# Final output stores moved to the sync queue, and a deeper centre/scale pipeline in the last layer norm

A Trainium2 kernel in raw Bass, reviewed for correctness before it was run.

## The reference

~~~python
import math
import jax
import jax.numpy as jnp
from jax import lax
import numpy as np
D_MODEL = 1024
BATCH = 1
SEQ = 256
DEPTH = 2
GRID_W = 64
CTX_LEN = 256
N_EVEN = (DEPTH + 1) // 2
N_ODD = DEPTH // 2
N_MOD = 9
DEEPNORM_ALPHA = (2.0 * DEPTH) ** 0.25
DEEPNORM_BETA = (8.0 * DEPTH) ** -0.25
LN_EPS = 1e-5
RMS_EPS = 1e-6
MACARON_WEIGHT = 0.5
FFN_HIDDEN = ((8 * D_MODEL // 3 + 255) // 256) * 256
HYENA_WIDTH = D_MODEL // 2
HYENA_ORDER = 2
HYENA_FILTERS = HYENA_ORDER - 1
HYENA_PROJ = (HYENA_ORDER + 1) * HYENA_WIDTH
HYENA_BANDS = 16
HYENA_EMB = 1 + 2 * HYENA_BANDS
HYENA_FILTER_HIDDEN = 64
HYENA_FAST_DECAY = 0.3
HYENA_SLOW_DECAY = 1.5
HYENA_TARGET = 1e-2
GLA_WIDTH = D_MODEL - HYENA_WIDTH
GLA_HEADS = 4
GLA_DV = GLA_WIDTH // GLA_HEADS
GLA_DK = GLA_DV // 2
GLA_QK = GLA_HEADS * GLA_DK
GLA_RANK = 16
GLA_TAU = 16.0
GLA_CHUNK = 64
EVEN_SIZES = (HYENA_PROJ, GLA_QK, GLA_QK, GLA_WIDTH, GLA_WIDTH, GLA_RANK, GLA_RANK)
EVEN_IN = HYENA_PROJ + 2 * GLA_QK + 2 * GLA_WIDTH + 2 * GLA_RANK
ATTN_HEAD_DIM = 128
ATTN_Q_HEADS = D_MODEL // ATTN_HEAD_DIM
ATTN_KV_HEADS = 2
ATTN_GROUP = ATTN_Q_HEADS // ATTN_KV_HEADS
ATTN_BLOCK = 128
ATTN_Q_WIDTH = ATTN_Q_HEADS * ATTN_HEAD_DIM
ATTN_KV_WIDTH = ATTN_KV_HEADS * ATTN_HEAD_DIM
ODD_IN = ATTN_Q_WIDTH + 2 * ATTN_KV_WIDTH
ROPE_THETA = 10000.0
ROPE_AXIS_PAIRS = ATTN_HEAD_DIM // 4
kernel_name = 'hybrid_hyena_gla_gqa_diffusion_trunk'
def layer_norm(x, g, b):
    xf = x.astype(jnp.float32)
    mu = jnp.mean(xf, -1, keepdims=True)
    var = jnp.mean(jnp.square(xf - mu), -1, keepdims=True)
    return ((xf - mu) * lax.rsqrt(var + LN_EPS) * g + b).astype(x.dtype)
def rms_norm(x, g):
    xf = x.astype(jnp.float32)
    return (xf * lax.rsqrt(jnp.mean(xf * xf, -1, keepdims=True) + RMS_EPS) * g).astype(x.dtype)
def mod_input(z, mm, slot):
    return z * (1.0 + mm[:, 3 * slot + 1]) + mm[:, 3 * slot]
def gated_post_norm(z, y, mm, slot, g, b):
    return layer_norm(DEEPNORM_ALPHA * z + mm[:, 3 * slot + 2] * y, g, b)
def swiglu(h, w1, w2):
    gate, up = jnp.split(h @ w1, 2, axis=-1)
    return (jax.nn.silu(gate) * up) @ w2
def ffn_sublayer(z, mm, slot, w1, w2, g, b):
    y = MACARON_WEIGHT * swiglu(mod_input(z, mm, slot), w1, w2)
    return gated_post_norm(z, y, mm, slot, g, b)
def split_sizes(t, sizes):
    idx, acc = [], 0
    for s in sizes[:-1]:
        acc += s
        idx.append(acc)
    return jnp.split(t, idx, axis=-1)
def short_conv3(u, w, b):
    up = jnp.pad(u, ((0, 0), (1, 1), (0, 0)))
    return up[:, :-2] * w[0] + up[:, 1:-1] * w[1] + up[:, 2:] * w[2] + b
def hyena_filter_spectrum(length, w1, b1, fr1, w2, b2, fr2, w3, b3):
    f32 = jnp.float32
    n = jnp.arange(length, dtype=f32)[:, None]
    t = jnp.linspace(0.0, 1.0, length, dtype=f32)[:, None]
    bands = jnp.linspace(1e-4, HYENA_BANDS - 1, HYENA_BANDS, dtype=f32)[None, :]
    ang = 2.0 * math.pi * n * bands / length
    feats = jnp.concatenate([t, jnp.cos(ang), -jnp.sin(ang)], axis=-1)
    h = jnp.sin(fr1.astype(f32) * (feats @ w1.astype(f32) + b1.astype(f32)))
    h = jnp.sin(fr2.astype(f32) * (h @ w2.astype(f32) + b2.astype(f32)))
    h = (h @ w3.astype(f32) + b3.astype(f32)).reshape(length, HYENA_FILTERS, 2, HYENA_WIDTH)
    max_decay = math.log(HYENA_TARGET) / HYENA_FAST_DECAY
    min_decay = math.log(HYENA_TARGET) / HYENA_SLOW_DECAY
    deltas = jnp.abs(jnp.linspace(min_decay, max_decay, HYENA_WIDTH, dtype=f32))
    h = h * jnp.exp(-t[:, :, None, None] * deltas)
    h_fwd, h_bwd = h[:, :, 0], h[:, :, 1]
    k = jnp.concatenate([h_fwd, jnp.zeros_like(h_fwd[:1]), jnp.flip(h_bwd[1:], axis=0)], axis=0)
    k = k * lax.rsqrt(jnp.sum(jnp.square(k), axis=0, keepdims=True) + 1e-6)
    return jnp.fft.rfft(k, axis=0)
def fft_long_conv(z, k_hat, skip):
    L = z.shape[1]
    z_hat = jnp.fft.rfft(z.astype(jnp.float32), n=2 * L, axis=1)
    y = jnp.fft.irfft(z_hat * k_hat, n=2 * L, axis=1)[:, :L]
    return (y + z.astype(jnp.float32) * skip).astype(z.dtype)
def hyena_mix(u, k_hat, conv_w, conv_b, skip):
    parts = jnp.split(short_conv3(u, conv_w, conv_b), HYENA_ORDER + 1, axis=-1)
    z = parts[0]
    for n in range(HYENA_FILTERS):
        z = fft_long_conv(z * parts[n + 1], k_hat[:, n], skip[n])
    return z * parts[HYENA_ORDER]
def gla_chunked(q, k, v, log_a, s0):
    f32 = jnp.float32
    Bn, L, H, _ = q.shape
    n = L // GLA_CHUNK
    def chunks(t):
        return t.reshape(Bn, n, GLA_CHUNK, H, t.shape[-1]).astype(f32)
    qc, kc, vc, gc = chunks(q), chunks(k), chunks(v), chunks(log_a)
    b = jnp.cumsum(gc, axis=2)
    b_last = b[:, :, -1:]
    q_in = qc * jnp.exp(b)
    k_in = kc * jnp.exp(-b)
    k_st = kc * jnp.exp(b_last - b)
    mask = jnp.tril(jnp.ones((GLA_CHUNK, GLA_CHUNK), dtype=bool))
    att = jnp.where(mask, jnp.einsum('bnchd,bnshd->bnhcs', q_in, k_in), 0.0)
    o_intra = jnp.einsum('bnhcs,bnshe->bnche', att, vc)
    ds = jnp.einsum('bnchd,bnche->nbhde', k_st, vc)
    decay = jnp.moveaxis(jnp.exp(b_last[:, :, 0]), 1, 0)
    def step(s, inp):
        dec, d = inp
        return dec[..., None] * s + d, s
    s_final, s_before = lax.scan(step, s0.astype(f32), (decay, ds))
    o_inter = jnp.einsum('bnchd,nbhde->bnche', q_in, s_before)
    o = (o_intra + o_inter).reshape(Bn, L, H, v.shape[-1])
    return o.astype(v.dtype), s_final
def gla_reverse(q, k, v, log_a, s0):
    o, s = gla_chunked(jnp.flip(q, 1), jnp.flip(k, 1), jnp.flip(v, 1), jnp.flip(log_a, 1), s0)
    return jnp.flip(o, 1), s
def even_mixer(a, ac, w_in, w_out, conv_w, conv_b, f_w1, f_b1, f_fr1, f_w2, f_b2, f_fr2, f_w3, f_b3,
               skip, gate_up, gate_b, norm_g, need_ctx):
    def project(z):
        Bn, L = z.shape[:2]
        hy, q, k, v, g, af, ab = split_sizes(z @ w_in, EVEN_SIZES)
        def heads(t, d):
            return t.reshape(Bn, L, GLA_HEADS, d)
        def log_gate(lo, j):
            return heads(jax.nn.log_sigmoid((lo @ gate_up[j] + gate_b[j]).astype(jnp.float32)) / GLA_TAU, GLA_DK)
        return (hy, heads(q, GLA_DK) * GLA_DK ** -0.5, heads(k, GLA_DK), heads(v, GLA_DV), g,
                log_gate(af, 0), log_gate(ab, 1))
    def hyena(hy):
        k_hat = hyena_filter_spectrum(hy.shape[1], f_w1, f_b1, f_fr1, f_w2, f_b2, f_fr2, f_w3, f_b3)
        return hyena_mix(hy, k_hat, conv_w, conv_b, skip)
    def gla_merge(o, g):
        Bn, L = g.shape[:2]
        return rms_norm(o, norm_g).reshape(Bn, L, GLA_WIDTH) * jax.nn.silu(g)
    hy, q, k, v, g, lf, lb = project(a)
    hyc, qc, kc, vc, gc, lfc, lbc = project(ac)
    s0 = jnp.zeros((ac.shape[0], GLA_HEADS, GLA_DK, GLA_DV), jnp.float32)
    oc_f, sc_f = gla_chunked(qc, kc, vc, lfc, s0)
    oc_b, sc_b = gla_reverse(qc, kc, vc, lbc, s0)
    o_f, _ = gla_chunked(q, k, v, lf, sc_f)
    o_b, _ = gla_reverse(q, k, v, lb, sc_b)
    y = jnp.concatenate([hyena(hy), gla_merge(o_f + o_b, g)], axis=-1) @ w_out
    yc = jnp.concatenate([hyena(hyc), gla_merge(oc_f + oc_b, gc)], axis=-1) @ w_out if need_ctx else None
    return y, yc
def rope_axis(x, ang):
    c = jnp.cos(ang)[None, :, None, :]
    s = jnp.sin(ang)[None, :, None, :]
    x1, x2 = jnp.split(x.astype(jnp.float32), 2, axis=-1)
    return jnp.concatenate([x1 * c - x2 * s, x2 * c + x1 * s], axis=-1)
def rope_2d(x, ang_r, ang_c):
    xr, xc = jnp.split(x, 2, axis=-1)
    return jnp.concatenate([rope_axis(xr, ang_r), rope_axis(xc, ang_c)], axis=-1).astype(x.dtype)
def gqa_attend(q, k, v):
    Bn, Lq = q.shape[:2]
    qg = q.reshape(Bn, Lq, ATTN_KV_HEADS, ATTN_GROUP, ATTN_HEAD_DIM)
    s = jnp.einsum('bqkgd,bskd->bkgqs', qg, k, preferred_element_type=jnp.float32) * ATTN_HEAD_DIM ** -0.5
    p = jax.nn.softmax(s, axis=-1).astype(v.dtype)
    o = jnp.einsum('bkgqs,bskd->bqkgd', p, v)
    return o.reshape(Bn, Lq, ATTN_Q_WIDTH)
def odd_mixer(a, ac, w_in, w_out, q_norm, k_norm, ang_r, ang_c, need_ctx):
    def project(z):
        Bn, L = z.shape[:2]
        q, k, v = jnp.split(z @ w_in, [ATTN_Q_WIDTH, ATTN_Q_WIDTH + ATTN_KV_WIDTH], axis=-1)
        q = rms_norm(q.reshape(Bn, L, ATTN_Q_HEADS, ATTN_HEAD_DIM), q_norm)
        k = rms_norm(k.reshape(Bn, L, ATTN_KV_HEADS, ATTN_HEAD_DIM), k_norm)
        return q, k, v.reshape(Bn, L, ATTN_KV_HEADS, ATTN_HEAD_DIM)
    q, k, v = project(a)
    q, k = rope_2d(q, ang_r, ang_c), rope_2d(k, ang_r, ang_c)
    qc, kc, vc = project(ac)
    k_all = jnp.concatenate([k, kc], axis=1)
    v_all = jnp.concatenate([v, vc], axis=1)
    Bn, S = a.shape[:2]
    q_blocks = q.reshape(Bn, S // ATTN_BLOCK, ATTN_BLOCK, ATTN_Q_HEADS, ATTN_HEAD_DIM).swapaxes(0, 1)
    o = lax.map(lambda qb: gqa_attend(qb, k_all, v_all), q_blocks)
    y = o.swapaxes(0, 1).reshape(Bn, S, ATTN_Q_WIDTH) @ w_out
    yc = gqa_attend(qc, kc, vc) @ w_out if need_ctx else None
    return y, yc
def setup_inputs(seed: int = 0) -> dict:
    key = jax.random.key(seed)
    ks = iter(jax.random.split(key, 48))
    f32 = jnp.float32
    D = D_MODEL
    def nrm(shape, scale):
        return scale * jax.random.normal(next(ks), shape, f32)
    return {
        'x': nrm((BATCH, SEQ, D), 1.0),
        'c': nrm((BATCH, D), 1.0),
        'ctx': nrm((BATCH, CTX_LEN, D), 1.0),
        'c_ctx': nrm((D,), 1.0),
        'ada_w': nrm((DEPTH, D, N_MOD * D), D ** -0.5),
        'ada_b': nrm((DEPTH, N_MOD * D), 0.02),
        'ln_g': 1.0 + nrm((DEPTH, 3, D), 0.02),
        'ln_b': nrm((DEPTH, 3, D), 0.02),
        'ffn_w1': nrm((DEPTH, 2, D, 2 * FFN_HIDDEN), D ** -0.5),
        'ffn_w2': nrm((DEPTH, 2, FFN_HIDDEN, D), DEEPNORM_BETA * FFN_HIDDEN ** -0.5),
        'even_w_in': nrm((N_EVEN, D, EVEN_IN), D ** -0.5),
        'even_w_out': nrm((N_EVEN, D, D), DEEPNORM_BETA * D ** -0.5),
        'hyena_conv_w': nrm((N_EVEN, 3, HYENA_PROJ), 3 ** -0.5),
        'hyena_conv_b': nrm((N_EVEN, HYENA_PROJ), 0.02),
        'hyena_f_w1': nrm((N_EVEN, HYENA_EMB, HYENA_FILTER_HIDDEN), HYENA_EMB ** -0.5),
        'hyena_f_b1': nrm((N_EVEN, HYENA_FILTER_HIDDEN), 0.1),
        'hyena_f_fr1': 1.0 + nrm((N_EVEN, HYENA_FILTER_HIDDEN), 0.1),
        'hyena_f_w2': nrm((N_EVEN, HYENA_FILTER_HIDDEN, HYENA_FILTER_HIDDEN), HYENA_FILTER_HIDDEN ** -0.5),
        'hyena_f_b2': nrm((N_EVEN, HYENA_FILTER_HIDDEN), 0.1),
        'hyena_f_fr2': 1.0 + nrm((N_EVEN, HYENA_FILTER_HIDDEN), 0.1),
        'hyena_f_w3': nrm((N_EVEN, HYENA_FILTER_HIDDEN, HYENA_FILTERS * 2 * HYENA_WIDTH), HYENA_FILTER_HIDDEN ** -0.5),
        'hyena_f_b3': nrm((N_EVEN, HYENA_FILTERS * 2 * HYENA_WIDTH), 0.02),
        'hyena_skip': nrm((N_EVEN, HYENA_FILTERS, HYENA_WIDTH), 0.1),
        'gla_gate_up': nrm((N_EVEN, 2, GLA_RANK, GLA_QK), GLA_RANK ** -0.5),
        'gla_gate_b': nrm((N_EVEN, 2, GLA_QK), 0.1),
        'gla_norm_g': 1.0 + nrm((N_EVEN, GLA_DV), 0.02),
        'attn_w_in': nrm((N_ODD, D, ODD_IN), D ** -0.5),
        'attn_w_out': nrm((N_ODD, D, D), DEEPNORM_BETA * D ** -0.5),
        'attn_q_norm': 1.0 + nrm((N_ODD, ATTN_HEAD_DIM), 0.02),
        'attn_k_norm': 1.0 + nrm((N_ODD, ATTN_HEAD_DIM), 0.02),
    }
def reference(x, c, ctx, c_ctx, ada_w, ada_b, ln_g, ln_b, ffn_w1, ffn_w2, even_w_in, even_w_out,
              hyena_conv_w, hyena_conv_b, hyena_f_w1, hyena_f_b1, hyena_f_fr1, hyena_f_w2, hyena_f_b2,
              hyena_f_fr2, hyena_f_w3, hyena_f_b3, hyena_skip, gla_gate_up, gla_gate_b, gla_norm_g,
              attn_w_in, attn_w_out, attn_q_norm, attn_k_norm):
    f32 = jnp.float32
    Bn, S = x.shape[:2]
    rows = S // GRID_W
    row = jnp.repeat(jnp.arange(rows, dtype=f32), GRID_W)
    col = jnp.tile(jnp.arange(GRID_W, dtype=f32), rows)
    inv_freq = ROPE_THETA ** (-jnp.arange(ROPE_AXIS_PAIRS, dtype=f32) / ROPE_AXIS_PAIRS)
    ang_r = row[:, None] * inv_freq
    ang_c = col[:, None] * inv_freq
    sc = jax.nn.silu(c)
    sc_ctx = jax.nn.silu(c_ctx)
    h, hc = x, ctx
    for i in range(DEPTH):
        need_ctx = i < DEPTH - 1
        m = (sc @ ada_w[i] + ada_b[i]).reshape(Bn, N_MOD, 1, D_MODEL)
        mc = (sc_ctx @ ada_w[i] + ada_b[i]).reshape(1, N_MOD, 1, D_MODEL)
        h = ffn_sublayer(h, m, 0, ffn_w1[i, 0], ffn_w2[i, 0], ln_g[i, 0], ln_b[i, 0])
        hc = ffn_sublayer(hc, mc, 0, ffn_w1[i, 0], ffn_w2[i, 0], ln_g[i, 0], ln_b[i, 0])
        a, ac = mod_input(h, m, 1), mod_input(hc, mc, 1)
        if i % 2 == 0:
            e = i // 2
            y, yc = even_mixer(a, ac, even_w_in[e], even_w_out[e], hyena_conv_w[e], hyena_conv_b[e],
                               hyena_f_w1[e], hyena_f_b1[e], hyena_f_fr1[e], hyena_f_w2[e], hyena_f_b2[e],
                               hyena_f_fr2[e], hyena_f_w3[e], hyena_f_b3[e], hyena_skip[e],
                               gla_gate_up[e], gla_gate_b[e], gla_norm_g[e], need_ctx)
        else:
            o = i // 2
            y, yc = odd_mixer(a, ac, attn_w_in[o], attn_w_out[o], attn_q_norm[o], attn_k_norm[o],
                              ang_r, ang_c, need_ctx)
        h = gated_post_norm(h, y, m, 1, ln_g[i, 1], ln_b[i, 1])
        h = ffn_sublayer(h, m, 2, ffn_w1[i, 1], ffn_w2[i, 1], ln_g[i, 2], ln_b[i, 2])
        if need_ctx:
            hc = gated_post_norm(hc, yc, mc, 1, ln_g[i, 1], ln_b[i, 1])
            hc = ffn_sublayer(hc, mc, 2, ffn_w1[i, 1], ffn_w2[i, 1], ln_g[i, 2], ln_b[i, 2])
    return h
_drawn_inputs = setup_inputs
def setup_inputs(seed=0):
    import zlib
    import numpy as np
    out = dict(_drawn_inputs(seed))
    spreads = {}
    factors = {'ctx': 2.882,
     'hyena_conv_b': 4.658,
     'hyena_f_b3': 2.97,
     'gla_gate_b': 8.0,
     'gla_norm_g': 8.0,
     'attn_q_norm': 8.0,
     'attn_k_norm': 8.0}
    for name, (base, spread) in spreads.items():
        noise = np.random.default_rng([zlib.crc32(name.encode()), seed]).standard_normal(out[name].shape)
        drawn = base * np.exp(spread * noise) if base else spread * noise
        out[name] = jnp.asarray(drawn.astype(out[name].dtype))
    for name, factor in factors.items():
        out[name] = (out[name] * factor).astype(out[name].dtype)
    return out
~~~

## The kernel before

This version passed the check below.

Parts that the change does not touch are left out, as marked.

~~~python
from contextlib import ExitStack
import numpy as np
import concourse.bass as bass
from concourse import mybir
ALU = mybir.AluOpType
ACT = mybir.ActivationFunctionType
F32 = mybir.dt.float32
F32R = mybir.dt.float32r
I32 = mybir.dt.int32
AX_X = mybir.AxisListType.X
P = 128
D = 1024
KC = D // P
SEQ = 256
CTX = 256
T = SEQ + CTX
TC = T // P
DEPTH = 2
FFN = ((8 * D // 3 + 255) // 256) * 256
HC = FFN // P
HH = HC // 2
ALPHA = (2.0 * DEPTH) ** 0.25
LN_EPS = 1e-5
RMS_EPS = 1e-6
HYW = D // 2
YC = HYW // P
NFREQ = 2 * SEQ
BANDS, FHID = 16, 64
EMB = 1 + 2 * BANDS
GH, GDV, GDK = 4, 128, 64
GCH = 64
NCH = T // GCH
RANK = 16
TAU = 16.0
NLAT = SEQ // GCH
DS_ORDER = (4, 7, 5, 6, 0, 3, 1, 2)
HD, QH, KVH = 128, 8, 2
GRID_W = 64
RING = 7
HI_RING = 6
AHEAD = 4
UCOL = 1024
UW2 = (6, 5)
THIRD = D
PIECES = 3 * KC
PAIRS = KC // 2
GATE_Q = 4 * PAIRS
QUEUE = 8
MAGIC = 0x5F3759DF
ROUND = 12582912.0
TWO_PI_HI, TWO_PI_MID = 6.28125, 0.0019353071795864769
PI_LOW = 3.1415925
BIG = float(np.finfo(np.float32).max)
# ... lines 54 to 63 left out
COL, NCOL = column_map()
FFNS = [
# ... lines 66 to 70 left out
ADA_ORDER = [(0, 0), (0, 1), (0, 2), (1, 0), (1, 1), (1, 2)]
SUB_OF_FFN = (0, 2, 3, 5)
STEPS = HH + KC
ADA_AT = {
# ... lines 75 to 80 left out
TURN_AT = {
# ... lines 82 to 87 left out
SUM_AT = {1: 7, 3: 7, 4: 7, 5: 4}
MODS_AT = {1: 7, 3: 7, 4: 7, 5: 4}
SPLIT_FROM = {0: 6, 1: 5, 2: 6, 3: 6, 4: KC, 5: KC}
NORM_STEPS = 15
# ... lines 92 to 112 left out
SQ_AT = counted(lambda c: True)
# ... lines 114 to 141 left out
def make_plan():
    p = Plan()
    def z_counts(m, half):
        for c, w in (z_order(m) if half else [(c, None) for c in range(KC)]):
            n = p.bump("z_ready")
            for g in ((0, 1) if w is None else (w,)):
                p.base[("z", m, half, c, g)] = n
            if half and c >= SPLIT_FROM[m] and w == 0:
                p.base[("part", m, c)] = p.bump("part_done")
    def ffn(fi):
# ... lines 152 to 204 left out
    for step in range(2 * QH + 1):
        if step < 2 * QH:
            p.base[("turned", step)] = p.job(("p_turned", p.bump("p_turned")), ("pt_read", p.bump("pt_read")))
        if step >= 2 and step % 2 == 0:
            p.base[("attn_o", step // 2 - 1)] = p.job(("attn_o", p.bump("attn_o")), ("attn_o_read", p.bump("attn_o_read")))
    proj("o_out", KC, "z_ready")
    ffn(3)
    return p
SEMAPHORES = (
# ... lines 214 to 218 left out
    "part_done", "mean_bcast", "z_ready", "s1_added", "sq_ready", "s2_added", "stat_sums", "diag_ready", "stat_bcast",
    "norm_step", "centred", "t_ready", "ahi_ready", "am_ready", "ah_ready", "a_ready", "out_ready", "out_stored", "dve_link", "act_link",
    "filter_h", "filter_h_read", "filter_sin", "filter_taps", "taps_read", "taps_mixed", "taps_squared", "squares_added",
    "spectrum", "spectrum_read", "nyquist", "nyquist_read", "tap_norm", "tap_norm_read",
# ... lines 223 to 231 left out
def hybrid_trunk(nc, x_t, par_d, w1_d, w2_d, ada_d, ew_d, ev_d, eo_d, ow_d, ov_d, oo_d, gu_d,
                 fw1_d, fw2_d, fw3_d, feats_d, window_d, dft_d, idft_d, bound_d, rope_d, out):
    plan = make_plan()
    NU = len(plan.units)
    with ExitStack() as ctx:
        s = {n: ctx.enter_context(nc.semaphore(n)) for n in SEMAPHORES}
        raw_in = [ctx.enter_context(nc.semaphore(f"raw_in{i}")) for i in range(RING)]
        ada_in = [ctx.enter_context(nc.semaphore(f"ada_in{i}")) for i in range(2)]
        x_in = [ctx.enter_context(nc.semaphore(f"x_in{i}")) for i in range(4)]
        first_in = [ctx.enter_context(nc.semaphore(f"first_in{i}")) for i in range(QUEUE)]
# ... lines 242 to 255 left out
        FOLD = top[0]
# ... lines 257 to 260 left out
        scol = put("scol", [P, 2, KC])
        hz = put("hz", [P, KC, T])
        A_HI = top[0]
        a_hi = put("a_hi", [P, KC, T], F32R)
        A_LO = top[0]
# ... lines 266 to 277 left out
        LAST_FROM = KC * T - room
        RAW = top[0]
# ... lines 280 to 282 left out
        ADA = top[0]
        ada = put("ada", [P, 2, THIRD])
        first = put("first", [P, QUEUE, THIRD], at=ADA)
        X = top[0]
        K = 1024
# ... lines 288 to 356 left out
        bank = [ctx.enter_context(nc.psum_tensor(f"bank{i}", [P, T], F32)) for i in range(8)]
# ... lines 358 to 425 left out
        E_U, E_J = plan.base[("e_low", 0)]
        O_U, O_J = plan.base[("o_q", 0)]
# ... lines 428 to 432 left out
        @block.sync
        def _(sp):
            pos = [0]
            def load_unit(n):
                cols = plan.units[n][2]
                if n - RING + 1 in aside:
                    sp.wait_ge(s["lo_ready"], n - RING + 1)
                elif n >= RING - 1:
                    sp.wait_ge(s["w_used"], n - RING + 2)
                sp.dma_start(raw[:, n % RING, 0:cols], unit_source(n)).then_inc(raw_in[n % RING], 16)
            def load_to(n):
                while pos[0] < min(n, NU):
                    load_unit(pos[0])
                    pos[0] += 1
            def load_ada(a, p):
                if p >= 2:
                    sp.wait_ge(s["ada_used"], ada_before(a) + p - 1)
                layer, slot = ADA_ORDER[a]
                k, third = divmod(p, 3)
                sp.dma_start(ada[:, p % 2, :], ada_d[layer, slot, k][:, third * THIRD:(third + 1) * THIRD])\
                    .then_inc(ada_in[p % 2], 16)
            def load_first(d):
                if d >= QUEUE:
                    sp.wait_ge(s["first_used"], d - QUEUE + 1)
                room = first[:, d % QUEUE, :]
                if d < GATE_Q:
                    g, q = divmod(d, PAIRS)
                    for kk in range(2):
                        src = ada_d[0, 0, 2 * q + kk].rearrange("p (s c) -> p s c", s=3)
                        sp.dma_start(room.rearrange("p (k s c) -> p k s c", k=2, s=2)[:, kk],
                                     src[:, 0:2, g * 2 * P:(g + 1) * 2 * P]).then_inc(first_in[d % QUEUE], 16)
                else:
                    sp.dma_start(room, ada_d[0, 0, d - GATE_Q][:, 2 * D:3 * D]).then_inc(first_in[d % QUEUE], 16)
            for t, d in ((feats, feats_d), (fw1, fw1_d), (fw2, fw2_d)):
                sp.dma_start(t[:], d).then_inc(s["filter_in"], 16)
            def load_x(g):
                sp.dma_start(hz[:, 2 * g:2 * g + 2, :], x_t[:, 2 * g:2 * g + 2, :]).then_inc(x_in[g], 16)
            for d in range(PAIRS):
                load_first(d)
            load_x(0)
            load_to(4)
            sp.dma_start(window[:], window_d).then_inc(s["window_in"], 16)
            for g in range(1, 4):
                for d in range(PAIRS * g, PAIRS * (g + 1)):
                    load_first(d)
                load_x(g)
                if g == 1:
                    sp.dma_start(dft0[:], dft_d).then_inc(s["dft0_in"], 16)
            load_to(RING - 1)
            for d in range(GATE_Q, GATE_Q + KC):
                load_first(d)
            for fi, (_, _, _, _, adas) in enumerate(FFNS):
                for half in range(2):
                    a = ADA_ORDER.index(adas[half]) if adas[half] else None
                    n0, _ = plan.base[("w1", fi, half)]
                    steps = ada_steps(a) if a else []
                    for step in range(STEPS):
                        load_to(n0 + 2 * step + RING - 1)
                        if a and step == (1 if a == 1 else 0):
                            if a == 1:
                                sp.wait_ge(s["first_used"], GATE_Q + KC)
                            else:
                                sp.wait_ge(s["ada_turned"], turned_before(a))
                            if a == 3:
                                sp.wait_ge(s["gla_out"], GH)
                            load_ada(a, 0)
                            load_ada(a, 1)
                        if a:
                            for p in range(2, PIECES):
                                if steps[p - 2] == step - 1:
                                    load_ada(a, p)
                if fi == 0 or fi == 2:
                    load_to(plan.base[("w1", fi + 1, 0)][0])
                if fi == 3:
                    load_to(NU)
        @block.gpsimd
        def _(pool):
            g = nc.gpsimd
            g.memset(scolp[:], 0.0).then_inc(s["scol_zeroed"], 1)
            g.memset(ident[:], 0.0).then_inc(s["ones_made"], 1)
            pool.wait_ge(s["ones_made"], 1)
            g.affine_select(out=ident[:], in_=ident[:], compare_op=ALU.not_equal, fill=1.0, base=0,
                            pattern=[[-1, P]], channel_multiplier=1).then_inc(s["ones_made"], 1)
            g.memset(ones[:], 1.0).then_inc(s["ones_made"], 1)
            g.memset(fh[:], 1.0).then_inc(s["ones_made"], 1)
            def add_squares(m):
                for c, w in z_order(m):
                    if 0 < c < KC - 1:
                        cols = slice(0, T if m < 4 else SEQ) if w is None else slice(w * SEQ, (w + 1) * SEQ)
                        g0 = w or 0
                        pool.wait_ge(s["sq_ready"], SQ_AT[m, c, g0])
                        if c > 1:
                            pool.wait_ge(s["s2_added"], S2_AT[m, c, g0] - 1)
                        g.tensor_tensor(sum2[:, cols], sum2[:, cols], sq[:, c % 2, cols],
                                        ALU.add).then_inc(s["s2_added"], 1)
            for i in range(1, 4):
                pool.wait_ge(s["taps_squared"], i + 1)
                if i > 1:
                    pool.wait_ge(s["squares_added"], i - 1)
                g.tensor_tensor(tsq[:, 0, :], tsq[:, 0, :], tsq[:, i, :], ALU.add).then_inc(s["squares_added"], 1)
            add_squares(0)
            pool.wait_ge(s["a_ready"], input_at(1, 1, KC - 1))
            pool.dma_start(gu[:], gu_d).then_inc(s["gla_in"], 16)
            g.memset(rst[:], 1.0).then_inc(s["rst_made"], 1)
            pool.wait_ge(s["rst_made"], 1)
            g.memset(rst[:].rearrange("p (c t) -> p c t", t=GCH)[:, :, 0:1], 0.0).then_inc(s["rst_made"], 1)
            pool.wait_ge(s["gate_rest"], 4)
            pool.dma_start(bound[:], bound_d).then_inc(s["gla_in"], 16)
            pool.dma_start(dft[:], dft_d).then_inc(s["dft_in"], 16)
            pool.dma_start(idft[:], idft_d).then_inc(s["dft_in"], 16)
            add_squares(1)
            add_squares(2)
            add_squares(3)
            pool.wait_ge(s["a_ready"], input_at(4, 1, KC - 1))
            pool.dma_start(rope[:], rope_d).then_inc(s["odd_in"], 16)
            add_squares(4)
            add_squares(5)
        @block.scalar
        def _(act):
            A = nc.scalar
            pos, links = [0], [0]
            act.dma_start(par[:], par_d).then_inc(s["par_in"], 16)
            act.dma_start(fw3[:], fw3_d).then_inc(s["taps_in"], 16)
            def scale_ada(a, p):
                k, third = divmod(p, 3)
                act.wait_ge(ada_in[p % 2], 16 * (ada_loads(a) + p // 2 + 1))
# ... lines 559 to 580 left out
            def apply_x(c):
# ... lines 582 to 585 left out
                for dst, done in ((a_hi[:, c, :], "ahi_ready"), (tmp_b[:, c % 2, :], "am_ready")):
                    for w in range(2):
                        cols = slice(w * SEQ, (w + 1) * SEQ)
                        ins = A.activation(dst[:, cols], hz[:, c, cols], ACT.Identity,
                                           bias=acol[:, 0, w, 1, c:c + 1], scale=acol[:, 0, w, 0, c:c + 1])
                    ins.then_inc(s[done], 1)
            def apply_norm(m, w, c):
# ... lines 593 to 598 left out
                input_free(act, n, c)
                A.activation(a_hi[:, c, cols], hz[:, c, cols], ACT.Identity, bias=acol[:, n, w, 1, c:c + 1],
                             scale=acol[:, n, w, 0, c:c + 1]).then_inc(s["ahi_ready"], 1)
                act.wait_ge(s["a_ready"], at - 4)
                A.activation(tmp_b[:, c // 2 % 2, c % 2 * SEQ:(c % 2 + 1) * SEQ], hz[:, c, cols], ACT.Identity,
                             bias=acol[:, n, w, 1, c:c + 1], scale=acol[:, n, w, 0, c:c + 1]).then_inc(s["am_ready"], 1)
            def keep(n, c):
                nz = T if n < 4 else SEQ
                if n == 0:
                    A.activation(hz[:, c, :], hz[:, c, :], ACT.Copy, scale=ALPHA).then_inc(s["ah_ready"], 1)
                else:
                    A.activation(hz[:, c, 0:nz], hz[:, c, 0:nz], ACT.Identity, bias=hcol[:, n, 1, c:c + 1],
                                 scale=hcol[:, n, 0, c:c + 1]).then_inc(s["ah_ready"], 1)
            def square_z(m, c, w=None):
# ... lines 613 to 615 left out
                if c >= 3:
                    act.wait_ge(s["s2_added"], S2_AT[m, c - 2, g0])
                A.activation(sum2[:, cols] if c == 0 else sq[:, c % 2, cols], hz[:, c, cols],
                             ACT.Square).then_inc(s["sq_ready"], 1)
            def norm_inputs(m, nu):
# ... lines 621 to 642 left out
            def ffn(fi):
                nt = FFNS[fi][3]
                def hidden_step(n, m, j):
# ... lines 646 to 648 left out
                    split_to(n + AHEAD + 1)
                    if half == 0 and j < KC:
                        keep(SUB_OF_FFN[fi], j)
                    act.wait_ge(s["hraw_ready"], m + 1)
                    A.copy(h_hi[:, j, 0:nt], tmp_b[:, m % 2, 0:nt]).then_inc(s["hhi_ready"], 1)
                    split_to(n + AHEAD + 2)
                    for p in (p for p in range(3) if a and ada_steps(a)[p] == j):
                        scale_ada(a, p)
                m = SUB_OF_FFN[fi]
                for half in range(2):
# ... lines 659 to 665 left out
                    for oc in range(SPLIT_FROM[m] if half else KC):
                        split_to(n1 + 2 * oc + 4)
                        if half == 1 and oc > 0:
                            square_z(m, oc - 1)
                if SPLIT_FROM[m] < KC:
# ... lines 671 to 693 left out
            def even_mixer():
# ... lines 695 to 717 left out
                for c in range(YC):
                    for part in range(3):
# ... lines 720 to 722 left out
                        job_ready(act, j)
                        if c >= 2 and part == 0:
                            act.wait_ge(s["zf_ready"], c - 1)
                        dst = part2[:, c, :] if part == 2 else cv[:, part, c % 2, :]
# ... lines 727 to 764 left out
            def odd_mixer():
# ... lines 766 to 785 left out
                        act.wait_ge(s["p_ready"], i - 3)
                    A.activation(pr[:, i % 4, :], bank[4 + i % 4][:], ACT.Exp,
                                 bias=att_stat[:, 1, i:i + 1], scale=att_stat[:, 0, i:i + 1],
                                 accum_out=att_stat[:, 2, i:i + 1]).then_inc(s["scores_read"], 1)
                def take_o(h):
                    act.wait_ge(s["attn_o"], h + 1)
                    A.copy(a_hi[:, h, 0:SEQ], jbank(plan.base[("attn_o", h)])[:, 0:SEQ]).then_inc(s["attn_hi"], 1)
                p_exp(0)
                p_exp(1)
                split_to(first_unit("o_v") + 5)
                for i in range(2 * QH):
                    if i + 2 < 2 * QH:
                        p_exp(i + 2)
                    j = plan.base[("turned", i)]
                    job_ready(act, j)
                    h, qb = divmod(i, 2)
                    if h >= 2:
                        act.wait_ge(s["attn_o"], h - 1)
                    A.copy(pt[:, h % 2, :, qb, :], jbank(j)[:].rearrange("p (c q) -> p c q", c=TC))\
                        .then_inc(s["pt_read"], 1)
                    if i % 2 == 1 and i >= 3:
                        take_o(i // 2 - 1)
                take_o(QH - 1)
                for c in range(KC):
                    split_to(first_unit("o_out") + c + 4)
                    if c > 0:
                        square_z(4, c - 1)
            act.wait_ge(s["par_in"], 16)
            act.wait_ge(s["scol_zeroed"], 1)
            A.activation(scolp[:, :, 0:2], par[:, COL["c"]:COL["c"] + 2 * KC].rearrange("p (w k) -> p k w", w=2),
                         ACT.Silu).then_inc(s["silu_c"], 1)
            A.activation(scol[:].rearrange("p a b -> p (a b)"), par[:, COL["c"]:COL["c"] + 2 * KC],
                         ACT.Silu).then_inc(s["silu_c"], 1)
            filter_and_slot_0()
            ffn(0)
            norm_inputs(0, E_U)
            even_mixer()
            norm_inputs(1, plan.base[("w1", 1, 0)][0])
            ffn(1)
            norm_inputs(2, plan.base[("w1", 2, 0)][0])
            ffn(2)
            norm_inputs(3, O_U)
            odd_mixer()
            norm_inputs(4, plan.base[("w1", 3, 0)][0])
            ffn(3)
            norm_inputs(5, NU)
            for c in range(KC):
                act.wait_ge(s["t_ready"], norm_at(5, 0, c))
                A.activation(hz[:, c, 0:SEQ], hz[:, c, 0:SEQ], ACT.Identity,
                             bias=pcol("ln_b", 5 * KC + c), scale=pcol("ln_g", 5 * KC + c)).then_inc(s["out_ready"], 1)
                act.wait_ge(s["out_ready"], c + 1)
                act.dma_start(out[c * P:(c + 1) * P, :], hz[:, c, 0:SEQ]).then_inc(s["out_stored"], 16)
            act.wait_ge(s["out_stored"], 16 * KC)
        @block.vector
        def _(dve):
            V = nc.vector
            pos, links = [0], [0]
            def link(ins):
                links[0] += 1
                ins.then_inc(s["dve_link"], 1)
                dve.wait_ge(s["dve_link"], links[0])
            def split_lo(n):
                cols = plan.units[n][2]
                dve.wait_ge(s["hi_ready"], n + 1)
                if n in aside:
                    if aside[n][2]:
                        dve.wait_ge(s["w_used"], aside[n][2])
                elif n >= 1:
                    dve.wait_ge(s["lo_ready"], n)
                V.tensor_tensor(lo_of(n)[:, 0:cols], raw[:, n % RING, 0:cols],
                                hi_of(n)[:, 0:cols].bitcast(F32), ALU.subtract).then_inc(s["lo_ready"], 1)
            def split_to(n):
                while pos[0] < min(n, NU):
                    split_lo(pos[0])
                    pos[0] += 1
            def add_ada(a, p):
                k, third = divmod(p, 3)
                if p < 3:
                    return
                dve.wait_ge(s["silu_c"], 2)
                dve.wait_ge(s["ada_used"], ada_before(a) + p)
                dve.wait_ge(ada_in[p % 2], 16 * (ada_loads(a) + p // 2 + 1))
                cols = slice(third * THIRD, (third + 1) * THIRD)
                for w in range(2 if a < 5 else 1):
                    ins = V.scalar_tensor_tensor(acc[:, w, cols], ada[:, p % 2, :], scol[:, w, k:k + 1],
                                                 acc[:, w, cols], ALU.mult, ALU.add)
                ins.then_inc(s["ada_used"], 1)
            def turn_ada(a, x):
                if a == 5 and x >= 3:
                    return
                w, third = divmod(x, 3)
                dve.wait_ge(s["ada_used"], ada_before(a + 1))
                if x >= 2:
                    dve.wait_ge(s["ada_turned"], turned_before(a) + x - 1)
                room = ada[:, x % 2, :]
                link(V.transpose(room, acc[:, w, third * THIRD:(third + 1) * THIRD]))
                n = THIRD // 32
                V.tensor_reduce(turned[:, w, third * n:(third + 1) * n], room.rearrange("p (b j) -> p b j", j=32),
                                AX_X, ALU.add).then_inc(s["ada_turned"], 1)
            def take_mods(a):
                nw = 2 if a < 5 else 1
                dve.wait_ge(s["mods_summed"], a)
                for w in range(nw):
# ... lines 889 to 912 left out
            def sum_z(m, c, j, half=1, group=None):
# ... lines 914 to 917 left out
                if c == 0:
                    dve.wait_ge(s["ah_ready"], KC * (m + 1))
                if half == 1 and m in SUB_OF_FFN:
                    dve.wait_ge(s["z_ready"], z_count(m, c, 0, 0))
                ws = groups(m) if group is None else (group,)
                for w in ws:
                    cols = slice(w * SEQ, (w + 1) * SEQ)
                    ins = V.scalar_tensor_tensor(hz[:, c, cols], jbank(j)[:, cols], acol[:, m, w, 2, c:c + 1],
                                                 hz[:, c, cols], ALU.mult, ALU.add)
                ins.then_inc(s["z_ready"], 1)
                if half == 0:
# ... lines 929 to 931 left out
                if c == 0:
                    V.tensor_copy(sum1[:, cols], hz[:, c, cols]).then_inc(s["s1_added"], 1)
                else:
                    dve.wait_ge(s["s1_added"], S1_AT[m, c, ws[0]] - 1)
                    V.tensor_tensor(sum1[:, cols], sum1[:, cols], hz[:, c, cols], ALU.add).then_inc(s["s1_added"], 1)
            def norm_step(m, w, i):
                y, var, tmp, u = (stat[:, r, 2 * w:2 * w + 2] for r in range(4))
# ... lines 939 to 973 left out
                ins.then_inc(s["norm_step" if i < 13 else "diag_ready"], 1)
            def centre(m, w, c):
                cols = slice(w * SEQ, (w + 1) * SEQ)
                if c == 0:
                    dve.wait_ge(s["mean_bcast"], of_group(m, w) + 1)
                V.scalar_tensor_tensor(tmp_a[:, c // 2 % 2, c % 2 * SEQ:(c % 2 + 1) * SEQ], bank[5 + 2 * w][:, 0:SEQ], -1.0 / D,
                                       hz[:, c, cols], ALU.mult, ALU.add).then_inc(s["centred"], 1)
            def scale(m, w, c):
                cols = slice(w * SEQ, (w + 1) * SEQ)
                if c == 0:
                    dve.wait_ge(s["stat_bcast"], of_group(m, w) + 1)
                dve.wait_ge(s["centred"], norm_at(m, w, c))
                V.tensor_tensor(hz[:, c, cols], tmp_a[:, c // 2 % 2, c % 2 * SEQ:(c % 2 + 1) * SEQ], bank[4 + 2 * w][:, 0:SEQ],
                                ALU.mult).then_inc(s["t_ready"], 1)
            def lower(m, w, c):
# ... lines 989 to 991 left out
                dve.wait_ge(s["ahi_ready"], at)
                dve.wait_ge(s["am_ready"], at)
                input_free(dve, n, c)
                V.tensor_tensor(a_lo[:, c, cols], tmp_b[:, c // 2 % 2, c % 2 * SEQ:(c % 2 + 1) * SEQ],
                                a_hi[:, c, cols].bitcast(F32), ALU.subtract).then_inc(s["a_ready"], 1)
            def normalise(m, nu, j0):
                first = SPLIT_FROM[m]
                if first < KC:
                    split_to(nu)
                    for c in range(first, KC):
                        sum_z(m, c, j0 + c, 1, 0)
                        split_to(nu + 3 + c - KC + 1)
                    for i in range(NORM_STEPS):
                        norm_step(m, 0, i)
                    centre(m, 0, 0)
                    for c in range(first, KC - 1):
                        sum_z(m, c, j0 + c, 1, 1)
                    split_to(nu + 4)
                    scale(m, 0, 0)
                    centre(m, 0, 1)
                    scale(m, 0, 1)
                    centre(m, 0, 2)
                    scale(m, 0, 2)
                    lower(m, 0, 0)
                    sum_z(m, KC - 1, j0 + KC - 1, 1, 1)
                    for c in range(3, KC):
                        at = 3 * (c - 3)
                        centre(m, 0, c)
                        norm_step(m, 1, at)
                        scale(m, 0, c)
                        norm_step(m, 1, at + 1)
                        lower(m, 0, c - 2)
                        norm_step(m, 1, at + 2)
                    lower(m, 0, KC - 2)
                    centre(m, 1, 0)
                    lower(m, 0, KC - 1)
                    for c in range(KC):
                        if c + 1 < KC:
                            centre(m, 1, c + 1)
                        scale(m, 1, c)
                        if m == 3 and c % 2 == 0:
                            split_to(nu + 5 + c // 2)
                        if c >= 1:
                            lower(m, 1, c - 1)
                    lower(m, 1, KC - 1)
                else:
                    for i in range(NORM_STEPS):
                        norm_step(m, 0, i)
                    if m < 5:
                        split_to(nu + 4)
                    centre(m, 0, 0)
                    for c in range(KC):
                        if c + 1 < KC:
                            centre(m, 0, c + 1)
                        scale(m, 0, c)
                        if m < 5 and c >= 1:
                            lower(m, 0, c - 1)
                    if m < 5:
                        lower(m, 0, KC - 1)
            def ffn(fi):
                _, _, _, nt, adas = FFNS[fi]
                def hidden_step(n, m, j, pieces):
                    split_to(n + AHEAD + 1)
                    for p in pieces[:1]:
                        add_ada(a, p)
                    dve.wait_ge(s["silu_ready"], m + 1)
                    dve.wait_ge(s["w_used"], n + 2)
                    V.tensor_tensor(tmp_b[:, m % 2, 0:nt], tmp_a[:, m % 2, 0:nt], jbank(j0 + n - n0 + 1)[:, 0:nt],
                                    ALU.mult).then_inc(s["hraw_ready"], 1)
                    dve.wait_ge(s["hhi_ready"], m + 1)
                    V.tensor_tensor(h_lo[:, j, 0:nt], tmp_b[:, m % 2, 0:nt],
                                    h_hi[:, j, 0:nt].bitcast(F32), ALU.subtract).then_inc(s["h_ready"], 1)
                    split_to(n + AHEAD + 2)
                    for p in pieces[1:]:
                        add_ada(a, p)
                for half in range(2):
                    a = ADA_ORDER.index(adas[half]) if adas[half] else None
                    n0, j0 = plan.base[("w1", fi, half)]
                    m0 = (2 * fi + half) * HH
                    steps = ada_steps(a) if a else []
                    def pieces(step):
                        return [p for p in range(PIECES) if a and steps[p] == step]
                    def turns(step):
                        return TURN_AT[a].get(step, ()) if a else ()
                    split_to(n0 + AHEAD)
                    for j in range(HH):
                        hidden_step(n0 + 2 * j, m0 + j, j, pieces(j))
                        for x in turns(j):
                            turn_ada(a, x)
                        if fi == half == j == 0:
                            take_gate()
                        if fi == half == 0 and j == 1:
                            filter_scale()
                    j1 = plan.base[("w2", fi, half)][1]
                    n1 = plan.base[("w2", fi, half)][0]
                    for oc in range(SPLIT_FROM[SUB_OF_FFN[fi]] if half else KC):
                        split_to(n1 + 2 * oc + 4)
                        sum_z(SUB_OF_FFN[fi], oc, j1 + oc, half)
                        for p in pieces(HH + oc):
                            add_ada(a, p)
                        for x in turns(HH + oc):
                            turn_ada(a, x)
                        if a and oc == MODS_AT.get(a):
                            take_mods(a)
            def filter_and_slot_0():
                bias0 = mods[:, 0, 0:2 * KC].rearrange("p (s c) -> p s c", s=2)
# ... lines 1098 to 1180 left out
            def even_mixer():
# ... lines 1182 to 1216 left out
                for c in range(YC):
                    for part in range(3):
# ... lines 1219 to 1231 left out
                        if part == 1:
                            dve.wait_ge(s["hy_read"], e + 1)
                            V.tensor_tensor(zf[:, c, :], cv[:, 0, c % 2, :], cv[:, 1, c % 2, :], ALU.mult)\
                                .then_inc(s["zf_ready"], 1)
                        if e % 2 == 1 and e < 8:
                            gate_qk(e // 2)
                take_mods(2)
# ... lines 1239 to 1325 left out
            def odd_mixer():
# ... lines 1327 to 1386 left out
                for i in range(2 * QH):
# ... lines 1388 to 1395 left out
                    if i == 2:
                        split_to(first_unit("o_v") + 5)
                    if i % 2 == 0 and i >= 4:
                        lower_o(i // 2 - 2)
                for h in range(QH - 2, QH):
# ... lines 1401 to 1422 left out
        def _(pe):
# ... lines 1424 to 1431 left out
            A_IN, H_IN = (a_hi, a_lo), (h_hi, h_lo)
# ... lines 1433 to 1449 left out
            def first_sum(d):
# ... lines 1451 to 1457 left out
                for k, j, at, col in todo:
                    ins = pe.matmul(bank[7][32 * j:32 * (j + 1), at * P:(at + 1) * P], scolp[:, k, :],
                                    room[:, col:col + P], start=(k == 0 and (d < GATE_Q or at == 0)),
                                    stop=(k == KC - 1), skip_group_check=True)
                ins.then_inc(s["first_used"], 1)
                if d < GATE_Q and d % PAIRS == PAIRS - 1:
                    pe.wait_ge(s["first_used"], d + 1)
                    pe.sem_inc(s["first_sums"], 1)
# ... lines 1466 to 1517 left out
            def first_four(m, n0, j0, ws):
                n = m + 1
                def part(w, k, u, lhs, rhs):
                    return pe.matmul(jbank(j0 + u)[:, w * SEQ:(w + 1) * SEQ], w_tile(n0 + u, k)(lhs),
                                     tokens(A_IN, k, SEQ, w * SEQ)(rhs), start=(k == w == lhs == rhs == 0),
                                     stop=(k == KC - 1 and rhs == 1), skip_group_check=True)
                for w in ws:
                    side = KC - 3 if w == ws[-1] else KC
                    for k in range(side):
# ... lines 1527 to 1534 left out
                        for u in range(4):
                            part(w, k, u, 0, 1)
                        if w == 0 and m < 4:
                            if k == 0:
                                norm_sums(m, 1)
# ... lines 1540 to 1551 left out
            def ffn(fi):
                _, _, _, nt, adas = FFNS[fi]
                n_sub = SUB_OF_FFN[fi]
                for half in range(2):
# ... lines 1556 to 1565 left out
                    for u in range(4, 2 * HH):
                        bank_read(pe, j0 + u)
                        project(n0 + u, j0 + u, nt)
                        if fi == half == 0 and u == 4:
                            gate_of_slot_0()
                            tap_norms()
# ... lines 1572 to 1576 left out
                    for oc in range(SPLIT_FROM[n_sub] if half else KC):
                        if a and oc == SUM_AT.get(a):
                            sum_mods(a)
                        bank_read(pe, j1 + oc)
                        for i, (n, k) in enumerate(units(oc)):
                            if k == 0:
                                unit_split(n)
                            if oc == 0 and i == HH - 1:
                                pe.wait_ge(s["h_ready"], m0 + HH)
                            ins = split_product(jbank(j1 + oc)[:, 0:nt], w_tile(n, k), tokens(H_IN, i, nt),
                                                i == 0, i == HH - 1)
                            if i in (UW2[0] - 1, HH - 1):
                                ins.then_inc(s["w_used"], 1)
                    if half and SPLIT_FROM[n_sub] < KC:
                        last_outputs(n_sub, j1, units, H_IN, HH)
            def filter_and_slot_0():
# ... lines 1593 to 1677 left out
            def even_mixer():
# ... lines 1679 to 1785 left out
                for top in range(2):
# ... lines 1787 to 1789 left out
                    for t in range(TC):
                        for b in range(2):
# ... lines 1792 to 1799 left out
                            for at, (h, lhs, rhs) in enumerate(terms):
                                ins = pe.matmul(bank[4 + t][b * GCH:(b + 1) * GCH, h * GDV:(h + 1) * GDV], lhs, rhs,
                                                start=(top == 0 and at == 0),
                                                stop=(top == 1 and at == len(terms) - 1), skip_group_check=True)
                        if top:
                            ins.then_inc(s["o_done"], 1)
# ... lines 1806 to 1828 left out
            def odd_mixer():
# ... lines 1830 to 1901 left out
                for i in range(2 * QH):
# ... lines 1903 to 1909 left out
                    ins.then_inc(s["p_turned"], 1)
                    if i % 2 == 0 and i >= 2:
                        head_out(i // 2 - 1)
                n0, j0 = first_unit("o_out"), first_job("o_out")
# ... lines 1914 to 2013 left out
def kernel(**inputs):
# ... lines 2015 to 2018 left out
    for n, a in enumerate(lay_out({k: np.asarray(v) for k, v in inputs.items()})):
        a = np.ascontiguousarray(a)
        arrays[f"in_{n}_dram"] = a
        args.append(nc.dram_tensor(f"in_{n}_dram", a.shape, mybir.dt.from_np(a.dtype), kind="ExternalInput").ap())
    args.append(nc.dram_tensor("out_dram", (D, SEQ), F32, kind="ExternalOutput").ap())
# ... lines 2024 to 2027 left out
~~~

## The change

The tail of the kernel is shortened. The eight output stores are issued from the sync engine, which is idle by then, so ScalarE runs its final scale-and-shift activations back to back without issuing DMAs between them. In the last normalisation (m == 5) VectorE centres four channel chunks ahead, filling all four quarter slots of `tmp_a`, so that each `scale` finds its centred input already complete. After each `scale(c)` the freed slot takes `centre(c + 4)`.

~~~diff
--- before.py
+++ after.py
@@ -504,8 +504,12 @@
                 if fi == 0 or fi == 2:
                     load_to(plan.base[("w1", fi + 1, 0)][0])
                 if fi == 3:
                     load_to(NU)
+            for c in range(KC):
+                sp.wait_ge(s["out_ready"], c + 1)
+                sp.dma_start(out[c * P:(c + 1) * P, :], hz[:, c, 0:SEQ]).then_inc(s["out_stored"], 16)
+            sp.wait_ge(s["out_stored"], 16 * KC)
         @block.gpsimd
         def _(pool):
             g = nc.gpsimd
             g.memset(scolp[:], 0.0).then_inc(s["scol_zeroed"], 1)
@@ -832,11 +836,8 @@
             for c in range(KC):
                 act.wait_ge(s["t_ready"], norm_at(5, 0, c))
                 A.activation(hz[:, c, 0:SEQ], hz[:, c, 0:SEQ], ACT.Identity,
                              bias=pcol("ln_b", 5 * KC + c), scale=pcol("ln_g", 5 * KC + c)).then_inc(s["out_ready"], 1)
-                act.wait_ge(s["out_ready"], c + 1)
-                act.dma_start(out[c * P:(c + 1) * P, :], hz[:, c, 0:SEQ]).then_inc(s["out_stored"], 16)
-            act.wait_ge(s["out_stored"], 16 * KC)
         @block.vector
         def _(dve):
             V = nc.vector
             pos, links = [0], [0]
@@ -1038,13 +1039,17 @@
                     for i in range(NORM_STEPS):
                         norm_step(m, 0, i)
                     if m < 5:
                         split_to(nu + 4)
-                    centre(m, 0, 0)
+                    ahead = 4 if m == 5 else 1
+                    for c in range(ahead):
+                        centre(m, 0, c)
                     for c in range(KC):
-                        if c + 1 < KC:
+                        if ahead == 1 and c + 1 < KC:
                             centre(m, 0, c + 1)
                         scale(m, 0, c)
+                        if ahead > 1 and c + ahead < KC:
+                            centre(m, 0, c + ahead)
                         if m < 5 and c >= 1:
                             lower(m, 0, c - 1)
                     if m < 5:
                         lower(m, 0, KC - 1)
~~~

## The check

The check is the build for the chip, then a run in the instruction-level simulator with its race detector on. The run must end, and the outputs must be finite and agree with the reference within bounds. The ways it can end:

A. it passes
B. a data race: two accesses to the same memory (SBUF, PSUM or DRAM) that nothing orders, a PSUM bank conflict among them
C. a semaphore race: a wait that different increments can meet, or an increment or clear that is not ordered with a wait and can change what the wait sees
D. deadlock or hang: instructions wait on each other for ever, whether the build finds the cycle, the simulator stops, or the run times out
E. NaN or inf turns up in an output or on the way
F. wrong values: finite, but they differ from the reference by more than the check allows
G. a read of memory that was never written or still holds another tile's data, or an access out of bounds
H. the build refuses the kernel: no space, an operand or instruction that the hardware rules do not allow, or a check of the builder such as low-precision accumulation
I. the chip stops the program with an error

## The review, before the run

**1. Slots of `tmp_a` in the last norm (least trusted).**
`centre` writes and `scale` reads `tmp_a[:, c // 2 % 2, c % 2 * SEQ:(c % 2 + 1) * SEQ]`. That gives four slots, and chunk c + 4 uses the slot of chunk c.

The new order for m == 5 is C0 C1 C2 C3, S0 C4, S1 C5, S2 C6, S3 C7, S4 to S7. C4 overwrites the slot that S0 has just read, as the very next VectorE instruction.

- S0's only waits are `stat_bcast` and `centred >= norm_at(5, 0, 0)`. The second proves that C0 is done and says nothing about S0.
- C4 has no wait, because `mean_bcast` is awaited only for c == 0.
- S0 raises `t_ready`, but VectorE never waits on it, and m == 5 has no `lower` to bring ScalarE's progress back.
- The same holds for S1/C5, S2/C6 and S3/C7. Only program order separates the four read-then-overwrite pairs.

The old order was C0, C1 S0, C2 S1, C3 S2, C4 S3. Before C4, S2 had waited for C2, which was issued after S0. With in-order completion, that wait shows S0 finished. For m == 4 and the split path, `lower` waits on `ahi_ready`, which ScalarE raises after `t_ready`, so the reuse there is ordered explicitly.

Whether bare program order satisfies the detector decides the result. The kernel's own code suggests it does not.

- The sync engine loads unit n after `w_used >= n - RING + 2`, from `n >= RING - 1` and where unit n - RING + 1 is not in `aside`. That fits `lo_of(n)` lying in raw slot (n - 1) % RING.
- `split_lo(n)` then overwrites what `split_lo(n - 1)` read, on the same engine. It pays `dve.wait_ge(s["lo_ready"], n)` for this and skips that wait for units in `aside`.
- `turn_ada` likewise waits on `ada_turned` before it reuses a room that its own earlier reduce read.

The Trainium skill's page "VectorE: DVE Perf Modes" calls the gap between vector instructions a start-to-start gap, not a visibility fence. What it measures is read-after-write. On silicon, an in-order stream would probably read the slot before overwriting it. Values would likely be right, so the danger is a reported race rather than wrong numbers. Three chunks ahead, or a wait on `t_ready`, would close it.

**2. `centred` to `scale`.** S(c) waits for c + 1 centres of this group, and C(c) always precedes it. Eight centres are issued: 4 + 4. Safe.

**3. `hz`.** C(c) reads chunk c before S(c) overwrites it, and the `centred` wait orders the two. ScalarE waits `t_ready` per chunk before its in-place activation. C(c + 4) touches another chunk. Safe.

**4. Output stores.** ScalarE raises `out_ready` once per chunk, eight in all. The sync engine waits for c + 1 before each store, so a store follows its activation. Eight DMAs add 16 each to `out_stored`, and the only wait is for the total, 16 * KC. No partial count is used, so completion order does not matter. No later activation touches a chunk being stored. Safe.

**5. Deadlock.** The stores stand after all weight loads in the sync stream, and no load depends on them. The visible dependencies of C1 to C3 are already met before `stat_bcast`. ScalarE no longer waits on the stores, but the sync engine does, so the kernel still drains.

**6. PSUM.** `centre` reads bank 5 while bank 4 may still be receiving the second broadcast, and `scale` waits `stat_bcast`. The banks differ, and the old order already overlapped this way. Safe.

**7. Early use of `tmp_a` slots 2 and 3.** They are now written before `stat_bcast`. The last visible user is FFN 3's product, which the `hraw_ready`/`hhi_ready` handshake closed long before. An alias in the omitted layout is possible but unlikely.

**8. Build and numerics.** Shapes, dtypes and arithmetic are unchanged. For m == 4, `ahead` is 1 and the sequence is identical to the old one.

Chances: A 0.29, B 0.64, C 0.02, D 0.01, E 0.01, F 0.01, G 0.01, H 0.01, I 0.00.
Forecast: B

## The result

The version failed with a data race.

~~~text
RaceCondition: Single-core race (core 0)
WRITE(tmp_a_80) without proper synchronization with prior op READ(tmp_a_80) which is DVE instruction #1766, but this WRITE is only synchronized with DVE instructions through #1762.
Prior Instruction I-7851 : DVE TensorTensor wait:S[centred]>=73 out=[dt.float32@hz_61_set:[[4096, 128], [1, 256]]] in=[dt.float32@tmp_a_80_set:[[1024, 128], [1, 256]], dt.float32@bank4_set:[[512, 128], [1, 256]]] op=AluOpType.mult  update:S[t_ready]++1
Current Instruction I-7852 : DVE TensorScalarPtr out=[dt.float32@tmp_a_80_set:[[1024, 128], [1, 256]]] in=[dt.float32@bank5_set:[[512, 128], [1, 256]], -0.0009765625, dt.float32@hz_61_set+2048:[[4096, 128], [1, 256]]] op0=AluOpType.mult reverse0=False op1=AluOpType.add reverse1=False apply_transpose=False is_tensor_scalar_addr=False is_scalar_tensor_tensor=True is_tensor_tensor_scan=False negate_second_output=False  update:S[centred]++1
~~~

## The repair

A later version passed the same check. Against the failing version:

~~~diff
--- before.py
+++ after.py
@@ -1041,20 +1041,21 @@
                     if m < 5:
                         split_to(nu + 4)
                     ahead = 4 if m == 5 else 1
                     for c in range(ahead):
                         centre(m, 0, c)
                     for c in range(KC):
                         if ahead == 1 and c + 1 < KC:
                             centre(m, 0, c + 1)
                         scale(m, 0, c)
-                        if ahead > 1 and c + ahead < KC:
-                            centre(m, 0, c + ahead)
+                        if ahead > 1 and 1 <= c and c - 1 + ahead < KC:
+                            dve.wait_ge(s["t_ready"], norm_at(m, 0, c - 1))
+                            centre(m, 0, c - 1 + ahead)
                         if m < 5 and c >= 1:
                             lower(m, 0, c - 1)
                     if m < 5:
                         lower(m, 0, KC - 1)
             def ffn(fi):
                 _, _, _, nt, adas = FFNS[fi]
                 def hidden_step(n, m, j, pieces):
                     split_to(n + AHEAD + 1)
                     for p in pieces[:1]:
~~~

## Why

**The fault.** `centre` writes and `scale` reads `tmp_a[:, c // 2 % 2, c % 2 * SEQ:(c % 2 + 1) * SEQ]`. That expression has four slots, so chunk c + 4 falls into the slot of chunk c. The change sets `ahead = 4 if m == 5 else 1` and places `centre(m, 0, c + ahead)` directly after `scale(m, 0, c)`. Write C for centre and S for scale. The VectorE order becomes C0 C1 C2 C3, S0 C4, S1 C5, S2 C6, S3 C7, S4 to S7.

**The numbers in the message.** Each m from 0 to 3 runs sixteen centres (two groups of eight) and m == 4 runs eight, so `centred` stands at 72 when the last norm starts. C0 makes it 73. The reported reader waits `S[centred]>=73`, which identifies it as S0. The reported writer reads `hz` at offset 2048. A chunk of `hz` has T = 512 elements, so this is chunk 4, and the writer is C4. Both touch the first slot of `tmp_a`.

The message says that C4 is ordered only through DVE instruction #1762, while S0 is #1766. If C0 is #1762, then C1, C2 and C3 are #1763 to #1765 and S0 is #1766, which fits exactly. S0's wait covers C0 and nothing later. C4 carries no wait, because `mean_bcast` is awaited only for c == 0. Nothing VectorE has waited on shows that S0 has finished its read, and the checker does not take program order as proof.

By the same count C5 follows only S1's wait on C1, C6 follows S2's wait on C2, and C7 follows S3's wait on C3. All of these centres stand before S0. The run stopped at the first pair, so the other three reports were not run.

**Why the earlier order passed.** It ran C0, C1 S0, C2 S1, C3 S2, C4 S3. Before C4, S2 had waited for C2, and C2 was issued after S0. The wait for `scale`'s own input thus covered the old reader of the slot as well. With four centres in front, every `centred` wait made before the last reuse points to a centre issued before S0.

**The repair.** The line that removes the race is `dve.wait_ge(s["t_ready"], norm_at(m, 0, c - 1))`. `scale` raises `t_ready` itself, so the wait proves that S(c - 1) has completed before `centre(m, 0, c - 1 + ahead)` overwrites its slot. This cures the ordering. It does not merely quiet the check.

The new order is C0 to C3, S0, S1, C4, S2, C5, S3, C6, S4, C7, S5 to S7. All eight centres are still issued, each before the scale that needs it. The added wait is for VectorE's own earlier instruction, so it closes no cycle.

Moving the centre one trip later, with `1 <= c`, does not cure anything by itself. Before C4 the waits would then reach C1, #1763, which is still short of S0 (count from the code, not run). The shift lets S(c) stand between the reader and the wait on it. The wait alone, placed right after S(c) in the failing order, should also satisfy the check (not run).

The moved output stores play no part. The repair does not touch them, and the version that holds them passed.

**Not settled.** The passing run shows that the repaired order is accepted. It does not show whether the unordered overwrite ever changed a value.

## On a chip

Nothing shown settles this: the Trainium skill's page "VectorE: DVE Perf Modes" says the gap between Vector instructions is not a data-visibility fence, but its measured failures are reads after writes, not a write after a read. In the code S0 and C4 walk the same 256 columns in the same direction on one in-order engine, so harm seems unlikely, but that is an inference and was not run.

## The review in hindsight

The forecast and the cause were right. The deciding step was to list the new order with slots and ask what each wait proves: "The second proves that C0 is done and says nothing about S0." The comparison with the old order, where S2's wait on C2 covered S0, explained why a sequence with the same slots had passed. The wait in `turn_ada` on its own `ada_turned` supported the view that program order alone is not accepted.

There is one real flaw, in the proposed cure: "Three chunks ahead, or a wait on `t_ready`, would close it." The second half is what the repair does. The first half was not counted out. With `ahead` at 3 the order is C0 C1 C2, S0 C3, S1 C4. Before C4 the latest wait is S1's on C1, and C1 was issued before S0, so the same pair would stay open. With `ahead` at 2, S2's wait on C2 comes before C4 and C2 follows S0, so that depth would be covered. `ahead` at 3 was not run.

## What to carry to other kernels

When a loop over rotating slots is made deeper, take each overwrite and find the wait that covers the slot's last reader; on one in-order compute engine, a wait on the producer proves at most what was issued up to that producer. A shallow pipeline can be ordered by such a producer wait by accident, and issuing producers earlier can remove the cover without deleting any wait. This holds within one engine too: this check did not accept program order between a read and the next instruction's overwrite. The remedy here was a wait on the semaphore that the reader itself raises, at the count that this reader brings it to.
